# A change to a kernel

A Trainium2 kernel in raw Bass. Each change is traced through the code before it is run; then its result is given, and at the end why.

## The inputs

From the reference program:

~~~python
D_MODEL = 1024
BATCH = 1
SEQ = 256
DEPTH = 2
NORM_EPS = 1e-6
N_MOD = 6
Q_BLOCK = 128
NEG_INF = -1e30
SSD_HEADS = 16
SSD_HEAD_DIM = 64
SSD_INNER = SSD_HEADS * SSD_HEAD_DIM
SSD_STATE = 128
SSD_GROUPS = 2
SSD_CONV = 4
SSD_CONV_CH = SSD_INNER + 2 * SSD_GROUPS * SSD_STATE
SSD_CHUNK = 128
MLA_HEADS = 8
MLA_Q_RANK = 384
MLA_KV_RANK = 256
MLA_NOPE = 64
MLA_ROPE = 32
MLA_V = 64
ROPE_THETA = 10000.0
GLA_HEADS = 4
GLA_DK = 128
GLA_DV = 256
GLA_GATE_RANK = 16
GLA_GATE_NORM = 16.0
GLA_CHUNK = 64
NSA_HEADS = 8
NSA_GROUPS = 2
NSA_HEAD_DIM = 64
NSA_CMP_BLOCK = 32
NSA_CMP_STRIDE = 16
NSA_CMP_HIDDEN = 256
NSA_SEL_BLOCK = 64
NSA_N_SEL = 16
NSA_WINDOW = 512
NSA_FORCE = 1e4
FFN_HIDDEN = -(-8 * D_MODEL // (3 * 256)) * 256
L0_SIZES = (SSD_INNER, SSD_CONV_CH, SSD_HEADS, MLA_Q_RANK, MLA_KV_RANK, MLA_ROPE)
L0_IN = sum(L0_SIZES)
L0_CAT = SSD_INNER + MLA_HEADS * MLA_V
L1_IN = sum(L1_SIZES)
L1_CAT = GLA_HEADS * GLA_DV + NSA_HEADS * NSA_HEAD_DIM
DEPTH_2 = 1
def setup_inputs(seed=0):
    out = dict(first_inputs(seed))
    for name, value in second_inputs(seed + 1).items():
        if name != "x":
            out[name + "_2"] = value
    return out
def setup_inputs(seed=0):
    import zlib
    import numpy as np
    out = dict(_drawn_inputs(seed))
    spreads = {}
    factors = {'l0_conv_b': 5.803,
     'l0_d_skip': 2.888,
     'l0_q_a_norm_g': 8.0,
     'l0_kv_a_norm_g': 3.098,
     'l1_ada_b': 2.788,
     'l1_b_gk': 8.0,
     'l1_cmp_pos': 3.804,
     'norm_mix_g_2': 8.0,
     'gmlp_norm_g_2': 8.0,
     'norm_xa_g_2': 8.0,
     'norm_mem_g_2': 8.0,
     'norm_ffn_g_2': 47.104,
     'final_g_2': 32.277}
    for name, (base, spread) in spreads.items():
        noise = np.random.default_rng([zlib.crc32(name.encode()), seed]).standard_normal(out[name].shape)
        drawn = base * np.exp(spread * noise) if base else spread * noise
        out[name] = jnp.asarray(drawn.astype(out[name].dtype))
    for name, factor in factors.items():
        out[name] = (out[name] * factor).astype(out[name].dtype)
    return out
~~~

## The kernel

This version passes the check below. Parts that the changes do not touch are left out, as marked.

~~~python
from contextlib import ExitStack
import numpy as np
import concourse.bass as bass
from concourse import mybir
F32 = mybir.dt.float32
F32R = mybir.dt.float32r
I32 = mybir.dt.int32
U32 = mybir.dt.uint32
ALU = mybir.AluOpType
ACT = mybir.ActivationFunctionType
AX = mybir.AxisListType.X
T = 256
EPS = 1e-6
NEG = -1e30
LOG_SET = "natural_log_exp_and_others"
TWO_PI_INV = float(np.float32(1.0 / (2.0 * np.pi)))
MAGIC = 12582912.0
PI_A = 6.28125
PI_B = float(np.float32(2.0 * np.pi - 6.28125) - np.float32(2.0 * np.pi - 6.28125) % np.float32(2.0 ** -20))
PI_C = float(np.float32(2.0 * np.pi - 6.28125 - PI_B))
PI_SAFE = 3.1415925
NRAW = 3
SLOT = 2048
NBLK = 3
BLK = 1024
SLOT_HEAD = np.array([g * 4 + j for j in range(4) for g in range(2)])
PV = [("ada_b0", 48), ("ada_b1", 48), ("g_mix_pre0", 8), ("g_mix_post0", 8), ("g_ffn_pre0", 8), ("g_ffn_post0", 8),
      ("g_mix_pre1", 8), ("g_mix_post1", 8), ("g_ffn_pre1", 8), ("g_ffn_post1", 8), ("c", 8),
      ("conv_w", 48), ("conv_b", 12), ("dt_bias", 1), ("a_log", 1), ("d_skip", 8), ("ssm_g", 8),
      ("qa_g", 3), ("kva_g", 2), ("b_gk", 4), ("gla_g", 2), ("cmp_pos", 16), ("g_mix2", 8), ("g_xa2", 8),
      ("g_mem2", 8), ("g_ffn2", 8), ("g_final2", 8)]
KC = [("ident", 128), ("ones", 128), ("tri", 128), ("iota", 128), ("cneg", 128), ("eps", 1), ("one", 1),
      ("inv", 1), ("sgn", 1), ("j16", 16), ("ind", 8)]
NARENA = 26368
STAGES = ("pro", "proj0", "ssd", "mla", "ffn0", "mix1", "gla", "nsa", "ffn1", "mix2", "moba", "xa", "route", "gates",
          "experts")
LOADS = ("kc", "pv", "x", "rst128", "pos", *[f"ada{g}{h}" for g in range(4) for h in range(2)], "gk2", "lm", "rst64",
         "cmp_w2", "cbias", "cmask", "alibi", "cos2", "sin2", "gmlp_ws", "gmlp_bs0", "gmlp_bs1", "gmlp_g", "mem",
         "subkeys", *[f"back{q}" for q in range(1, 8)])
ALL, ROT, ACC = list(range(8)), [4, 5, 6, 7], [0, 1, 2, 3]
HALVES = list(range(16, 32)) + list(range(16))
LEVELS = (0, 32, 16, 8, 4, 2, 1)
FILLS = (2, 2, 2, 1, 1, 1, 2)
NPRE = 22
# ... lines 45 to 50 stand in the diff
def steps(i):
    n = STEP1 - STEP0
    return range((i - STEP0) * 64 // n, (i - STEP0 + 1) * 64 // n) if STEP0 <= i < STEP1 else range(0)
def offsets(spec):
    out, at = {}, 0
    for name, n in spec:
        out[name] = (at, n)
        at += n
    return out, at
class Counts:
    def __init__(self):
        self.of, self.first = {}, True
    def note(self, key, sem, n):
        if self.first:
            assert key not in self.of, key
            self.of[key] = (sem, n)
        assert self.of[key] == (sem, n), key
    def at(self, *key):
        return self.of.get(key, (None, 1)) if self.first else self.of[key]
class Done:
    def __init__(self, counts, sems):
        self.counts, self.sems = counts, sems
    def begin(self, stage):
        self.sem, self.n = self.sems[stage], 0
    def __call__(self, *keys):
        self.n += 1
        self.last = (self.sem, self.n)
        for key in keys:
            self.counts.note(key, *self.last)
        return self.sem, 1
    def mark(self, *key):
        self.counts.note(key, *self.last)
class Silent:
    def then_inc(self, sem, n):
        return self
    def wait_ge(self, sem, n):
        return self
    def issue(self, *args, **kw):
        return self
    matmul = transpose = activation = preload_act_table_set = tensor_tensor = tensor_scalar = issue
    scalar_tensor_tensor = tensor_copy = copy_predicated = tensor_reduce = reciprocal = tensor_tensor_scan = memset = issue
    stream_shuffle = max = max_index = match_replace = dma_start = issue
class Banks:
    def __init__(self, counts, tiles):
        self.counts, self.tiles, self.of = counts, tiles, {}
    def begin(self):
        self.turn, self.order, self.holds = 0, ALL, {}
    def take(self, e, *key):
        b = self.order[self.turn % len(self.order)]
        self.turn += 1
        self.hold(e, b, *key)
        return self.tiles[b]
    def hold(self, e, b, *key):
        if b in self.holds:
            e.wait_ge(*self.counts.at("out", *self.holds[b]))
        self.of[key], self.holds[b] = b, key
    def tile(self, *key):
        return self.tiles[self.of[key]] if key in self.of else self.tiles[0]
def weight_order():
    out = []
    def some(name, *which):
        out.extend((name, i) for i in which)
    def ffn(layer):
        for i in range(11):
            some(f"w_gate{layer}", i)
            some(f"w_up{layer}", i)
            if i:
                some(f"w_down{layer}", i - 1)
        some(f"w_down{layer}", 10)
    for name, n in (("w_low", 3), ("w_xbc", 6), ("w_z", 4), ("w_out0a", 1), ("w_qh", 2), ("w_kh", 2), ("w_kvv", 1)):
        some(name, *range(n))
    some("w_out0a", 1, 2, 3)
    some("w_out0b", 0, 1)
    ffn(0)
    for name, n in (("w_glr", 1), ("w_gqk", 4), ("w_gv", 4), ("w_gg", 4), ("w_ncd", 2), ("w_nq", 2), ("w_ngate", 1),
                    ("cmp_w1", 2), ("w_nks", 1)):
        some(name, *range(n))
    some("cmp_w1", 2, 3)
    for name, n in (("w_nvs", 1), ("w_out1a", 4), ("w_out1b", 2)):
        some(name, *range(n))
    ffn(1)
    for name, n in (("w_mqk", 4), ("w_gu", 2), ("w_gmv", 2), ("w_mv", 2), ("w_gab", 8), ("gmlp_proj", 2),
                    ("moba_proj", 2), ("w_out2", 4), ("xa_k", 2), ("xa_v", 1), ("xa_q", 2)):
        some(name, *range(n))
    some("xa_v", 1)
    some("xa_o", 0, 1)
    some("peer_q", *range(8))
    some("peer_down", *range(NST // 2))
    some("peer_up", *range(NST // 2))
    for i in range(NST // 2, 64):
        some("peer_down", i)
        some("peer_up", i)
    return out
WHOLE = ("w_qh", "w_kh", "w_kvv", "w_ngate", "cmp_w1")
class Weights:
    def __init__(self, counts, D, raw, whi, wlo, slots):
        self.counts, self.D, self.raw, self.whi, self.wlo, self.slots = counts, D, raw, whi, wlo, slots
        self.slabs = weight_order()
        self.slab_no = {key: n for n, key in enumerate(self.slabs)}
        self.blocks, self.block_no = [], {}
        def ahead(keys):
            for name, i in keys:
                for half in range(-(-D[name][i].shape[1] // BLK)):
                    self.block_no[name, i, half] = len(self.blocks)
                    self.blocks.append((name, i, half))
        order = [key for key in self.slabs if key[0] not in WHOLE]
        first = order.index(("peer_up", 0))
        ahead(order[:first])
        def half_slab(name, k):
            self.block_no[name, k // 2, k % 2] = len(self.blocks)
            self.blocks.append((name, k // 2, k % 2))
        for i in range(NST - 1):
            half_slab("peer_up", i)
        for i in range(NST, 128):
            half_slab("peer_down", i)
            half_slab("peer_up", i - 1)
        half_slab("peer_up", 127)
    def begin(self):
        self.at_pe, self.at_slab, self.at_hi, self.at_lo = -1, 0, 0, {"V": 0, "G": 0}
    def slab(self, n):
        name, i = self.slabs[n]
        k = n % NRAW
        return self.raw[:, k * SLOT:k * SLOT + self.D[name][i].shape[1]], (self.slots[k], 16 * (n // NRAW + 1))
    def last(self, name, i, width=128):
        at = i * width
        return self.block_no[name, at // SLOT, (at % SLOT) // BLK]
    def lo_engine(self, j):
# ... lines 178 to 184 stand in the diff
        w, ready = self.slab(self.slab_no[name, i])
        k = (j % NBLK) * BLK
        return w[:, half * BLK:half * BLK + cols], self.whi[:, k:k + cols], self.wlo[:, k:k + cols], ready
    def tile(self, e, name, i, width=128):
        at = i * width
        j = self.last(name, i, width)
        if j != self.at_pe:
            self.at_pe = j
            self.at_slab = max(self.at_slab, self.slab_no[self.blocks[j][:2]])
            e.wait_ge(*self.counts.at("lo", j))
        _, hi, lo, _ = self.parts(j)
        c = at % BLK
        return hi[:, c:c + width], lo[:, c:c + width], j if c + width == hi.shape[1] else None
    def whole(self, e, name, i):
        w, ready = self.slab(self.slab_no[name, i])
        self.at_slab = max(self.at_slab, self.slab_no[name, i])
        e.wait_ge(*ready)
        return w
    def due(self):
        return self.at_slab + 4
class Memory:
    def __init__(self, sb):
        self.arena, self.top = sb("arena", [128, NARENA]), 0
        self.raw = sb("raw", [128, NRAW * SLOT])
        self.whi, self.wlo = sb("whi", [128, NBLK * BLK], F32R), sb("wlo", [128, NBLK * BLK], F32R)
        hhi, hlo = sb("hhi", [128, 2048], F32R), sb("hlo", [128, 2048], F32R)
        chi, clo = sb("chi", [128, 2048], F32R), sb("clo", [128, 2048], F32R)
        self.pv_t, self.kc_t = sb("pv_t", [128, offsets(PV)[1]]), sb("kc_t", [128, offsets(KC)[1]])
        self.x_t, self.hT_t = sb("x_t", [128, 2048]), sb("hT_t", [128, 2048])
        self.mod_t, self.gs_t = sb("mod_t", [128, 96]), sb("gs_t", [128, 24])
        self.rs_t, self.small = sb("rs_t", [128, 1024]), sb("small", [128, 64])
        def tiles8(ap):
            return ap[:, :].rearrange("p (a t) -> p a t", a=8)
        self.hH, self.hL, self.cH, self.cL = tiles8(hhi), tiles8(hlo), tiles8(chi), tiles8(clo)
        self.hT = tiles8(self.hT_t)
        self.x, self.upd = (ap[:, :].rearrange("p (a c) -> p a c", a=2) for ap in (self.x_t, self.hT_t))
        self.rs4 = self.rs_t[:, :].rearrange("p (a t) -> p a t", a=4)
        self.silu_c, self.coef, self.gate_g = self.gs_t[:, 0:8], self.gs_t[:, 8:16], self.gs_t[:, 16:24]
        pvo, kco = offsets(PV)[0], offsets(KC)[0]
        def pv(name, i=0, n=None, rows=128):
            o, w = pvo[name]
            return self.pv_t[0:rows, o + i:o + i + (w if n is None else n)]
        def kc(name, i=0, n=None, rows=128):
            o, w = kco[name]
            return self.kc_t[0:rows, o + i:o + i + (w if n is None else n)]
        self.pv, self.kc = pv, kc
        self.ident, self.ones, self.tri, self.iota = kc("ident"), kc("ones"), kc("tri"), kc("iota")
        self.places()
    def alloc(self, n, *dims):
        ap = self.arena[:, self.top:self.top + n]
        self.top += n
        assert self.top <= NARENA, self.top
        if len(dims) == 2:
            return ap.rearrange("p (a b) -> p a b", a=dims[0])
        if len(dims) == 3:
            return ap.rearrange("p (a b c) -> p a b c", a=dims[0], b=dims[1])
        return ap
    def places(self):
        alloc = self.alloc
        self.tmp = alloc(2048, 8, T)
        self.junk = self.arena[:, 0:1024]
        self.diag = self.arena[:, 1024:1280].rearrange("p (a c) -> p a c", a=2)
        self.ada_acc, self.ada_ring = alloc(512), alloc(2048, 2, 1024)
        mark = self.top
        self.first_layer()
        self.top = mark
        self.act = alloc(1024, 4, T)
        self.top = mark
        self.second_layer()
        self.top = mark
        self.second_block()
        self.top = 0
        self.peer()
        self.top = 0
        self.top = 4096
        self.fin, self.rows_end = alloc(2048, 2, 1024), alloc(1024)
    def first_layer(self):
        alloc = self.alloc
        self.rst = alloc(T)[0:16, :]
        self.cosT, self.sinT = alloc(T), alloc(T)
# ... lines 265 to 278 left out
        self.xd, self.xdd, self.dec, self.st = alloc(2048, 2, 1024), alloc(1024), alloc(16), alloc(1024)
# ... lines 280 to 358 left out
def program(nc, D, out_dram):
    with ExitStack() as ctx:
# ... lines 361 to 370 left out
        V = Done(counts, {s: sem(f"vector_{s}") for s in STAGES})
        A = Done(counts, {s: sem(f"scalar_{s}") for s in STAGES})
        G = Done(counts, {s: sem(f"gpsimd_{s}") for s in STAGES})
# ... lines 374 to 381 left out
        net = Net(m, psum, pairs, counts, P, V, A, G, landed, ada_landed, spilled, kept, out_sent, W, banks, D, spill_dram,
# ... lines 383 to 402 left out
class Net:
    def __init__(self, m, psum, pairs, counts, P, V, A, G, landed, ada_landed, spilled, kept, out_sent, W, banks, D,
                 spill_dram, out):
        self.m, self.psum, self.pairs, self.at, self.P, self.V, self.A, self.G = m, psum, pairs, counts.at, P, V, A, G
# ... lines 407 to 497 left out
        for half in range(2):
# ... lines 499 to 574 left out
            for kt in range(nk // 128):
                e.wait_ge(*self.at("out", nm, "turn", h0, kt))
    def pe_heads(self, e, nm, qt, v_of, PT):
        self.pe_turned(e, nm, 8, 128 * (qt + 1))
        ps = self.banks.take(e, nm, "heads")
        for h in range(8):
            for kt in range(qt + 1):
                i = e.matmul(ps[64 * (h % 2):64 * (h % 2) + 64, (h // 2) * 128:(h // 2 + 1) * 128], v_of(h, kt),
                             PT[:, kt, h, :], start=kt == 0, stop=kt == qt, skip_group_check=True)
        i.then_inc(*self.P(("full", nm, "heads")))
    def pe_pro(self, e):
        m = self.m
        self.pe_norm(e, "mix0", m.x)
        for g in range(4):
            ps = self.banks.take(e, "mod", g)
            if g % 2:
                for k in range(8):
                    e.wait_ge(*self.at("scaled", g, k))
                    for j in range(4):
                        i = e.matmul(ps[:, j * 128:(j + 1) * 128], m.ada4[:, g, k // 2, (k % 2) * 512 + j * 128:
                                                                         (k % 2) * 512 + j * 128 + 128], m.ones,
                                     start=k == 0 and j == 0, stop=k == 7, skip_group_check=True)
            else:
                e.wait_ge(*self.at("summed", g))
                for j in range(4):
                    i = e.matmul(ps[:, j * 128:(j + 1) * 128], m.acc4[:, g, j * 128:(j + 1) * 128], m.ones, start=j == 0,
                                 stop=True, skip_group_check=True)
            i.then_inc(*self.P(("full", "mod", g)))
        self.P.mark("end", "pro", "P")
    def pe_proj0(self, e):
        m = self.m
        for i in range(3):
            self.pe_linear(e, "w_low", i, 8, 2, m.hH, m.hL, None if i else "mix0", eager=True)
        for i in range(6):
            self.pe_linear(e, "w_xbc", i, 8, 2, m.hH, m.hL)
            if i == 0:
                e.wait_ge(*self.at("low_squares"))
                self.pe_rstd(e, "qa", [range(0, 3)], m.tmp, lambda j: None)
                self.pe_rstd(e, "kva", [range(3, 5)], m.tmp, lambda j: None)
        e.wait_ge(*self.at("cs"))
        ps = self.banks.take(e, "dt_cs")
        for c in range(2):
            e.transpose(ps[:, 16 * c:16 * c + 16], m.dt[:, c * 128:(c + 1) * 128], m.kc("ident", 0, 16, 16))
            i = e.transpose(ps[:, 32 + 16 * c:48 + 16 * c], m.cs[:, c * 128:(c + 1) * 128], m.kc("ident", 0, 16, 16))
        i.then_inc(*self.P(("full", "dt_cs")))
    def pe_decays(self, e, h0):
        m = self.m
        ps = self.banks.take(e, "decay", h0)
        for i in range(2):
            t = e.matmul(ps[:, i * 256:(i + 1) * 256], bc(m.kc("ident", h0 + i, 1, 16), [16, 128]), m.cs, start=True,
                         stop=True, skip_group_check=True)
        t.then_inc(*self.P(("full", "decay", h0)))
    def pe_ssd(self, e):
        m = self.m
        for i in range(4):
            self.pe_linear(e, "w_z", i, 8, 2, m.hH, m.hL, eager=True)
            self.pe_decays(e, 4 * i)
            self.pe_decays(e, 4 * i + 2)
            if i < 2:
                e.wait_ge(*self.at("xc", 5))
                for j0 in range(0, 8, 4):
                    ps = self.banks.take(e, "xs", i, j0)
                    for j in range(4):
                        t = e.transpose(ps[:, j * 128:(j + 1) * 128], m.xc[:, j0 + j, i * 128:(i + 1) * 128], m.ident)
                    t.then_inc(*self.P(("full", "xs", i, j0)))
            elif i == 2:
                ps = self.banks.take(e, "b_tok")
                for g in range(2):
                    t = e.transpose(ps[:, g * 128:(g + 1) * 128], m.xc[:, 8 + g, 0:128], m.ident)
                t.then_inc(*self.P(("full", "b_tok")))
                ps = self.banks.take(e, "cb_scores")
                for c in range(2):
                    for g in range(2):
                        t = e.matmul(ps[:, (2 * c + g) * 128:(2 * c + g + 1) * 128], m.xc[:, 8 + g, c * 128:(c + 1) * 128],
                                     m.xc[:, 10 + g, c * 128:(c + 1) * 128], start=True, stop=True, skip_group_check=True)
                t.then_inc(*self.P(("full", "cb_scores")))
        e.wait_ge(*self.at("xdd"))
        e.wait_ge(*self.at("out", "b_tok"))
        for g in range(2):
            ps = self.banks.take(e, "state", g)
            e.matmul(ps[:, :], m.b_tok[:, g, :], m.xdd[:, g * 512:(g + 1) * 512], start=True, stop=True,
                     skip_group_check=True).then_inc(*self.P(("full", "state", g)))
        for i in range(0, 8, 2):
            if i % 4 == 0:
                e.wait_ge(*self.at("mixed", i // 4))
                e.wait_ge(*self.at("out", "state", i // 4))
            ps = self.banks.take(e, "y", i)
            for i2 in range(2):
                for hh in range(2):
                    h = 2 * (i + i2) + hh
                    o = ps[64 * hh:64 * hh + 64, i2 * 256:i2 * 256 + 256]
                    e.matmul(o[:, 0:128], m.xd[:, 0, 64 * h:64 * h + 64], m.E[:, 0, h, :], start=True, stop=True,
                             skip_group_check=True)
                    e.matmul(o[:, 128:256], m.xd[:, 1, 64 * h:64 * h + 64], m.E[:, 1, h, :], start=True, stop=False,
                             skip_group_check=True)
                    t = e.matmul(o[:, 128:256], m.st[:, 64 * h:64 * h + 64], m.cd[:, h, :], start=False, stop=True,
                                 skip_group_check=True)
            t.then_inc(*self.P(("full", "y", i)))
        self.P.mark("end", "ssd", "P")
    def pe_heads_in(self, e, name, i, kt, x, rows):
        w = self.W.whole(e, name, i).rearrange("p (k c) -> p k c", k=kt)
        for h0 in range(4 * i, 4 * i + 4, 2):
            ps = self.banks.take(e, name, h0)
            for h in (h0, h0 + 1):
                for k in range(kt):
                    t = e.matmul(ps[0:rows, (h - h0) * 256:(h - h0) * 256 + T], w[:, k, (h % 4) * rows:(h % 4 + 1) * rows],
                                 x[:, k, :], start=k == 0, stop=k == kt - 1, skip_group_check=True)
            keys = [("whole", name, i)] if h0 % 4 else []
            t.then_inc(*self.P(("full", name, h0), *keys))
    def pe_mla(self, e):
        m = self.m
        e.wait_ge(*self.at("low_normed"))
        for i in range(2):
            self.pe_heads_in(e, "w_qh", i, 3, m.qa, 96)
        self.pe_rstd(e, "ssm", [range(0, 4), range(4, 8)], m.tmp, lambda j: e.wait_ge(*self.at("y_square", j // 2 * 2)))
        for i in range(2):
            self.pe_heads_in(e, "w_kh", i, 2, m.kva, 64)
        w = self.W.whole(e, "w_kvv", 0).rearrange("p (k c) -> p k c", k=2)
        for tt in range(2):
            ps = self.banks.take(e, "w_kvv", tt)
            for k in range(2):
                t = e.matmul(ps[:, :], m.kva[:, k, tt * 128:(tt + 1) * 128], w[:, k, :], start=k == 0, stop=k == 1,
                             skip_group_check=True)
            keys = [("whole", "w_kvv", 0)] if tt else []
            t.then_inc(*self.P(("full", "w_kvv", tt), *keys))
        self.P.mark("mla_in", "P")
        self.banks.order = ROT
        e.wait_ge(*self.at("mla_rope"))
        e.wait_ge(*self.at("out", "w_kvv", 1))
        for qt in range(2):
            nk = 128 * (qt + 1)
            def score(out, h):
                return e.matmul(out, m.qn[0:96, h, qt * 128:(qt + 1) * 128], m.kn[0:96, h, 0:nk], start=True, stop=True,
                                skip_group_check=True)
            self.pe_scores(e, f"mla{qt}", 8, nk, score)
            self.pe_out(e, "w_out0a", range(4 * qt, 4 * qt + 4), m.cH, m.cL, qt == 0, False, "mix0_post", "ssm")
            self.pe_turn(e, f"mla{qt}", 8, nk, m.St0)
            self.pe_heads(e, f"mla{qt}", qt, lambda h, kt: m.vt0[:, kt, 64 * h:64 * h + 64], m.PT0)
        self.pe_gate_rows(e, "mix0_post", 0, 2, 0, 4)
        self.pe_heads_split(e, "mla")
        self.pe_out(e, "w_out0b", range(4), m.hH, m.hL, False, True, "mix0_post")
    def pe_heads_split(self, e, nm):
        for qt in range(2):
            e.wait_ge(*self.at("out", f"{nm}{qt}", "heads"))
    def pe_ffn0(self, e):
        self.pe_ffn(e, 0)
    def pe_ffn1(self, e):
        self.pe_ffn(e, 1)
    def pe_ffn(self, e, layer):
        m = self.m
        self.P.mark("end", f"mixer{layer}", "P")
        self.pe_norm(e, f"ffn{layer}", m.x)
        for i in range(11):
            self.pe_linear(e, f"w_gate{layer}", i, 8, 2, m.hH, m.hL, None if i else f"ffn{layer}")
            self.pe_linear(e, f"w_up{layer}", i, 8, 2, m.hH, m.hL)
            if i:
                self.pe_down(e, layer, i - 1)
        self.pe_gate_rows(e, f"ffn{layer}_post", layer, 5, *(() if layer else (1, 1)))
        self.pe_down(e, layer, 10)
    def pe_down(self, e, layer, i):
        m, nm = self.m, f"ffn{layer}_post"
        if i == 0:
            for b in ACC:
                self.banks.hold(e, b, nm, "acc", b)
        e.wait_ge(*self.at("hi", f"act{layer}", i))
        e.wait_ge(*self.at("lo", f"act{layer}", i))
# ... lines 741 to 745 left out
    def pe_mix1(self, e):
# ... lines 747 to 750 left out
        self.pe_linear(e, "w_glr", 0, 8, 1, m.hH, m.hL, "mix1")
        for i in range(4):
            self.pe_linear(e, "w_gqk", i, 8, 2, m.hH, m.hL)
            if i == 0:
                e.wait_ge(self.landed["gk2"], 16)
                e.wait_ge(*self.at("out", "w_glr", 0))
# ... lines 757 to 762 left out
    def pe_gla(self, e):
# ... lines 764 to 768 left out
        e.wait_ge(*self.at("out", "w_gqk", 3))
# ... lines 770 to 901 left out
    def pe_mix2(self, e):
# ... lines 903 to 906 left out
        for i in range(4):
            self.pe_linear(e, "w_mqk", i, 8, 2, m.hH, m.hL, None if i else "mix2")
# ... lines 909 to 925 left out
    def pe_moba(self, e):
# ... lines 927 to 947 left out
        for i in range(4):
            self.pe_linear(e, "gmlp_proj", i, 4, 2, m.cH[:, 4:8, :], m.cL[:, 4:8, :])
        self.P.mark("gates_read", "P")
        self.pe_heads_split(e, "moba")
        for i in range(4):
            self.pe_linear(e, "moba_proj", i, 4, 2, m.cH[:, 0:4, :], m.cL[:, 0:4, :])
        self.banks.order = ROT
        self.pe_out(e, "w_out2", range(4), m.hH, m.hL, True, False, "w_out2", "merged")
        self.pe_norm(e, "mem", m.mem)
        self.pe_out(e, "w_out2", range(4, 8), m.hH, m.hL, False, True, "w_out2", "merged")
    def pe_xa(self, e):
        m = self.m
        for i in range(2):
            self.pe_linear(e, "xa_k", i, 8, 2, m.cH, m.cL, None if i else "mem")
        self.pe_norm(e, "xa", m.x)
        self.pe_linear_tok(e, "xa_v", 0, 8, m.cH, m.cL)
        for i in range(2):
            self.pe_linear(e, "xa_q", i, 8, 2, m.hH, m.hL, None if i else "xa")
        e.wait_ge(*self.at("out", "xa_q", 1))
# ... lines 967 to 971 left out
        self.pe_linear_tok(e, "xa_v", 1, 8, m.cH, m.cL)
# ... lines 973 to 982 left out
        self.pe_out(e, "xa_o", range(4), m.hH, m.hL, True, True, "xa_o")
# ... lines 984 to 1007 left out
    def pe_expert_down(self, e, i):
        m = self.m
        ps = self.banks.take(e, "expert", i)
        for k in range(8):
            self.pe_mm3(e, ps[:, 0:T], self.W.tile(e, "peer_down", 8 * i + k), m.hH[:, k, :], m.hL[:, k, :], k == 0, k == 7,
# ... lines 1013 to 1067 left out
    def cut_lo(self, e, X, upto):
        who = "V" if X is self.V else "G"
# ... lines 1070 to 1079 left out
        m, V = self.m, self.V
# ... lines 1081 to 1129 left out
        m, V = self.m, self.V
# ... lines 1131 to 1149 left out
        m, V = self.m, self.V
# ... lines 1151 to 1155 left out
        m, V = self.m, self.V
# ... lines 1157 to 1160 left out
        m, V = self.m, self.V
# ... lines 1162 to 1167 left out
        m, V = self.m, self.V
# ... lines 1169 to 1189 left out
        m, V = self.m, self.V
# ... lines 1191 to 1202 left out
        m, V = self.m, self.V
# ... lines 1204 to 1241 left out
        m, V = self.m, self.V
# ... lines 1243 to 1294 left out
    def ve_proj0(self, e):
        m, V = self.m, self.V
        e.memset(m.xb[:, :, 0:3], 0.0).then_inc(*V(("xb_zero",)))
        for i in range(3):
            self.ve_linear(e, "w_low", i, 8, 2, eager=True)
            if i == 1:
                e.wait_ge(*self.at("out", "w_low", 1))
# ... lines 1302 to 1348 left out
        m, V = self.m, self.V
# ... lines 1350 to 1357 left out
    def ve_ssd(self, e):
        m, V = self.m, self.V
# ... lines 1360 to 1379 left out
        e.wait_ge(*self.at("xd", 0))
        e.tensor_tensor(out=m.xdd.rearrange("p (h d) -> p h d", d=64), in0=m.xd[:, 0, :].rearrange("p (h d) -> p h d", d=64),
# ... lines 1382 to 1401 left out
        m, V = self.m, self.V
# ... lines 1403 to 1437 left out
        m, V = self.m, self.V
# ... lines 1439 to 1461 left out
    def ve_mix1(self, e):
        m, V = self.m, self.V
# ... lines 1464 to 1467 left out
        self.ve_linear(e, "w_glr", 0, 8, 1)
        e.wait_ge(*self.at("full", "w_glr", 0))
        e.tensor_copy(m.glr, self.banks.tile("w_glr", 0)[0:16, 0:T]).then_inc(*V(("out", "w_glr", 0)))
        for i in range(4):
            self.ve_linear(e, "w_gqk", i, 8, 2)
# ... lines 1473 to 1490 left out
    def ve_gla(self, e):
        m, V = self.m, self.V
# ... lines 1493 to 1502 left out
        for lev in range(7):
# ... lines 1504 to 1520 left out
            if lev < 6:
                d4, x4, q4, k4 = (halves_of(ap, n) for ap in (m.Dl, xf, qf, kf))
                if lev == 0:
                    e.wait_ge(*self.at("out", "w_gqk", 3))
# ... lines 1525 to 1565 left out
        m, V = self.m, self.V
# ... lines 1567 to 1578 left out
        m, V = self.m, self.V
# ... lines 1580 to 1585 left out
        m, V = self.m, self.V
# ... lines 1587 to 1654 left out
    def ve_mix2(self, e):
        m, V = self.m, self.V
# ... lines 1657 to 1662 left out
        for i in range(4):
            self.ve_linear(e, "w_mqk", i, 8, 2)
            if i % 2:
                x = (m.mq, m.mk)[i // 2]
                e.wait_ge(*self.at("out", "w_mqk", i))
# ... lines 1668 to 1691 left out
        m, V = self.m, self.V
# ... lines 1693 to 1708 left out
    def ve_moba(self, e):
        m, V = self.m, self.V
# ... lines 1711 to 1723 left out
        for i in range(4):
            s = slice(2 * i, 2 * i + 2)
            self.ve_linear(e, "gmlp_proj", i, 4, 2)
            p = self.banks.tile("gmlp_proj", i)[:, :].rearrange("p (a t) -> p a t", a=2)
            e.wait_ge(*self.at("full", "gmlp_proj", i))
            e.wait_ge(*self.at("out", "w_gab", 4 + i))
            e.scalar_tensor_tensor(out=m.gb[:, s, :], in0=m.gb[:, s, :], scalar=1.0, in1=p, op0=ALU.add,
                                   op1=ALU.mult).then_inc(*V(("out", "gmlp_proj", i)))
        e.wait_ge(*V.last)
        for i in range(4):
            s = slice(2 * i, 2 * i + 2)
            self.ve_linear(e, "moba_proj", i, 4, 2)
            p = self.banks.tile("moba_proj", i)[:, :].rearrange("p (a t) -> p a t", a=2)
            e.wait_ge(*self.at("full", "moba_proj", i))
            e.scalar_tensor_tensor(out=m.ga[:, s, :], in0=m.ga[:, s, :], scalar=1.0, in1=p, op0=ALU.add,
                                   op1=ALU.mult).then_inc(*V(("out", "moba_proj", i)))
# ... lines 1740 to 1746 left out
        self.ve_out(e, "w_out2", range(4))
# ... lines 1748 to 1750 left out
        self.cut_lo(e, V, self.W.last("w_out2", 31) + 3)
        self.ve_normed(e, "mem", m.pv("g_mem2"), None, None, m.cH, m.cL)
        self.ve_out(e, "w_out2", range(4, 8))
    def ve_xa(self, e):
        m, V = self.m, self.V
        self.ve_sum(e, "w_out2", "xa")
        for i in range(2):
            self.ve_linear(e, "xa_k", i, 8, 2)
        self.cut_lo(e, V, self.W.last("xa_v", 0, 256) + 2)
        self.ve_normed(e, "xa", m.pv("g_xa2"), None, None, m.hH, m.hL)
        self.ve_linear_tok(e, "xa_v", 0, 8)
        for i in range(2):
            self.ve_linear(e, "xa_q", i, 8, 2)
        self.ve_scores(e, "xa", 8, 256, 128.0 ** -0.5, None, m.St2)
        self.ve_linear_tok(e, "xa_v", 1, 8)
# ... lines 1766 to 1768 left out
        self.ve_out(e, "xa_o", range(4), 1)
        self.ve_sum(e, "xa_o", "peer")
        V.mark("end", "xa", "V")
    def ve_top16(self, e, nm, rows, wait):
        V = self.V
# ... lines 1774 to 1789 left out
        m, V = self.m, self.V
# ... lines 1791 to 1822 left out
    def ve_block(self, e, i):
        self.cut_lo(e, self.V, self.W.last("peer_down", 8 * i))
    def ve_bits(self, e, w):
        m, V = self.m, self.V
# ... lines 1827 to 1830 left out
        m, V = self.m, self.V
# ... lines 1832 to 1842 left out
    def ve_unpack(self, e):
        m, V = self.m, self.V
# ... lines 1845 to 1855 left out
        self.ve_block(e, VLO0)
# ... lines 1857 to 1865 left out
        self.ve_block(e, VLO0 + 1)
        self.ve_bits(e, 0)
        self.ve_block(e, VLO0 + 2)
        e.wait_ge(*V.last)
        self.ve_pick(e, 0, 0)
        self.ve_block(e, VLO0 + 3)
        self.ve_bits(e, 1)
        self.ve_block(e, VLO0 + 4)
        e.wait_ge(*V.last)
        self.ve_pick(e, 1, 0)
        self.ve_block(e, VLO0 + 5)
        for b in range(1, 4):
# ... lines 1878 to 1880 left out
            if b < 3:
                self.ve_block(e, VLO0 + 5 + b)
# ... lines 1883 to 1889 left out
        self.ve_cuts(e, "peer_down", 8 * STEP0 - 1)
    def ve_gates(self, e):
        m, V = self.m, self.V
# ... lines 1893 to 1899 left out
        for i in range(STEP0, NST):
            for n in steps(i):
                self.ve_one_hots(e, n)
            self.ve_cuts(e, "peer_down", 8 * i + 7)
    def ve_one_hots(self, e, n):
        m, V = self.m, self.V
# ... lines 1906 to 1916 left out
        m, V = self.m, self.V
# ... lines 1918 to 1939 left out
    def ve_experts(self, e):
        m, V = self.m, self.V
        self.ve_weigh(e, 0)
        for i in range(128):
            if i + 1 >= NST and i < 127:
                self.ve_cuts(e, "peer_down", 8 * (i + 2) - 1)
# ... lines 1946 to 2024 left out
    def se_x_square(self, e, nm, src, tt, half, at=48):
# ... lines 2026 to 2040 left out
    def se_norm(self, e, nm, src, at=48):
# ... lines 2042 to 2062 left out
        for half in range(2):
# ... lines 2064 to 2108 left out
    def se_proj0(self, e):
        m, A = self.m, self.A
        self.se_linear(e, "w_low", 0, 8, 2, m.qa[:, 0:2, :])
        self.se_linear(e, "w_low", 1, 8, 2)
        p = self.banks.tile("w_low", 1)[:, :].rearrange("p (a t) -> p a t", a=2)
        e.wait_ge(*self.at("full", "w_low", 1))
        e.activation(m.qa[:, 2:3, :], p[:, 0:1, :], ACT.Copy, scale=1.0).then_inc(*A())
        e.activation(m.kp, p[:, 1, :], ACT.Copy, scale=1.0).then_inc(*A(("out", "w_low", 1)))
        self.se_linear(e, "w_low", 2, 8, 2, m.kva)
# ... lines 2118 to 2227 left out
    def se_mix1(self, e):
# ... lines 2229 to 2231 left out
        self.se_normed(e, "mix1", m.coef, m.mod(1, 0), m.hH, "w_glr")
        for eng in "PVG":
            e.wait_ge(*self.at("end", "ffn0", eng))
        self.se_linear(e, "w_glr", 0, 8, 1)
        for i in range(4):
            self.se_linear(e, "w_gqk", i, 8, 2, (m.gq, m.gk)[i // 2][:, 2 * (i % 2):2 * (i % 2) + 2, :],
# ... lines 2238 to 2322 left out
    def se_mix2(self, e):
        m, A = self.m, self.A
        A.mark("end", "ffn1", "A")
        self.se_normed(e, "mix2", m.pv("g_mix2"), None, m.hH, "w_mqk")
        for eng in "PVG":
            e.wait_ge(*self.at("end", "ffn1", eng))
        for i in range(4):
            self.se_linear(e, "w_mqk", i, 8, 2, (m.mq, m.mk)[i // 2][:, 2 * (i % 2):2 * (i % 2) + 2, :])
# ... lines 2331 to 2344 left out
    def se_moba(self, e):
# ... lines 2346 to 2359 left out
        for i in range(4):
            self.se_linear(e, "gmlp_proj", i, 4, 2)
        for i in range(4):
            s = slice(2 * i, 2 * i + 2)
            self.se_linear(e, "moba_proj", i, 4, 2)
# ... lines 2365 to 2369 left out
        self.se_out(e, "w_out2", range(4))
# ... lines 2371 to 2373 left out
        self.cut_hi(e, self.W.last("w_out2", 31) + 3)
        self.se_normed(e, "mem", m.pv("g_mem2"), None, m.cH)
        self.se_out(e, "w_out2", range(4, 8))
    def se_xa(self, e):
        m, A = self.m, self.A
        self.se_norm(e, "xa", "w_out2")
        for i in range(2):
            self.se_linear(e, "xa_k", i, 8, 2, m.mq[:, 2 * i:2 * i + 2, :])
        self.cut_hi(e, self.W.last("xa_v", 0, 256) + 2)
        self.se_normed(e, "xa", m.pv("g_xa2"), None, m.hH)
        self.se_linear_tok(e, "xa_v", 0, 8, m.vt2[:, :, 0:256])
        for i in range(2):
            self.se_linear(e, "xa_q", i, 8, 2, m.mk[:, 2 * i:2 * i + 2, :])
        self.se_scores(e, "xa", 8, 256, m.St2)
        self.se_linear_tok(e, "xa_v", 1, 8, m.vt2[:, :, 256:512])
# ... lines 2389 to 2391 left out
        self.se_out(e, "xa_o", range(4), 1)
        self.se_norm(e, "peer", "xa_o")
# ... lines 2394 to 2420 left out
    def se_expert_down(self, e, i):
        m = self.m
        self.se_cuts(e, "peer_down", 8 * i + 7)
# ... lines 2424 to 2452 left out
    def gpsimd(self, e):
        e.wait_ge(self.landed["kc"], 16)
        e.wait_ge(self.landed["pv"], 16)
        for stage, run in (("pro", self.ge_pro), ("proj0", self.ge_proj0), ("ssd", self.ge_ssd), ("mla", self.ge_mla),
# ... lines 2457 to 2459 left out
            self.G.begin(stage)
            run(e)
    def ge_cuts(self, e, name, last, width=128):
        self.cut_lo(e, self.G, self.W.last(name, last, width) + 2)
    def ge_normed(self, e, nm, out, H, L):
        for j in range(1, 8, 2):
            e.wait_ge(*self.at("hi", nm, j))
            e.wait_ge(*self.at("whole", nm, j))
            e.tensor_tensor(out=L[:, j, :], in0=out[:, j, :], in1=H[:, j, :].bitcast(F32), op=ALU.subtract).then_inc(
                *self.G(("lo", nm, j)))
    def ge_split(self, e, nm, x):
        m = self.m
        for j in range(8):
            e.wait_ge(*self.at("hi", nm, j))
            e.tensor_tensor(out=m.cL[:, j, :], in0=x[:, j, :], in1=m.cH[:, j, :].bitcast(F32), op=ALU.subtract).then_inc(
                *self.G(("lo", nm, j)))
    def ge_pro(self, e):
        m = self.m
        self.cut_lo(e, self.G, 2)
# ... lines 2479 to 2481 left out
    def ge_proj0(self, e):
        self.ge_cuts(e, "w_low", 47)
        self.ge_cuts(e, "w_xbc", 95)
    def ge_ssd(self, e):
        m = self.m
        for i in range(4):
            self.ge_cuts(e, "w_z", 16 * i + 15)
            if i < 2:
                e.wait_ge(*self.at("out", "xs", i, 4))
                e.wait_ge(*self.at("out", "dt_cs"))
                e.tensor_tensor(out=m.xd[:, i, :].rearrange("p (h d) -> p h d", d=64),
                                in0=m.xs_tok[:, i, :].rearrange("p (h d) -> p h d", d=64),
                                in1=bc(m.dt_tok[:, i, :].unsqueeze(2), [128, 16, 64]), op=ALU.mult).then_inc(
                                    *self.G(("xd", i)))
# ... lines 2496 to 2507 left out
    def ge_ffn(self, e, layer):
        m = self.m
        self.G.mark("end", f"mixer{layer}", "G")
        self.cut_lo(e, self.G, self.W.last(f"w_gate{layer}", 0) + 2)
# ... lines 2512 to 2518 left out
    def ge_mix1(self, e):
        m = self.m
        self.G.mark("end", "ffn0", "G")
        self.cut_lo(e, self.G, self.W.last("w_glr", 0) + 2)
        self.ge_normed(e, "mix1", m.hT, m.hH, m.hL)
        self.G.mark("end", "mix1_split", "G")
        self.ge_cuts(e, "w_glr", 7)
        self.ge_cuts(e, "w_gqk", 63)
# ... lines 2527 to 2537 left out
        for at in (0, 2, 4, 6):
            self.ge_cuts(e, "w_out1a", 8 * (at + 2) - 1)
        self.ge_cuts(e, "w_out1b", 31)
    def ge_mix2(self, e):
        m = self.m
        self.G.mark("end", "ffn1", "G")
        self.cut_lo(e, self.G, self.W.last("w_mqk", 0) + 2)
        self.ge_cuts(e, "w_mqk", 63)
        self.ge_cuts(e, "w_gu", 31)
        self.ge_cuts(e, "w_gmv", 15, 256)
    def ge_moba(self, e):
# ... lines 2549 to 2551 left out
        self.ge_cuts(e, "gmlp_proj", 31)
        self.ge_cuts(e, "moba_proj", 31)
        self.ge_cuts(e, "w_out2", 31)
        self.cut_lo(e, self.G, self.W.last("w_out2", 31) + 3)
        self.ge_cuts(e, "w_out2", 63)
    def ge_xa(self, e):
        m = self.m
        self.ge_cuts(e, "xa_k", 31)
        self.cut_lo(e, self.G, self.W.last("xa_v", 0, 256) + 2)
        self.ge_cuts(e, "xa_v", 7, 256)
        self.ge_cuts(e, "xa_q", 31)
        self.ge_cuts(e, "xa_v", 15, 256)
        self.ge_cuts(e, "xa_o", 31)
        self.G.mark("end", "xa", "G")
    def ge_route(self, e):
        m = self.m
        self.cut_lo(e, self.G, self.W.last("peer_q", 0) + 2)
        self.ge_cuts(e, "peer_q", 127)
        self.ge_cuts(e, "peer_down", 8 * NPRE - 1)
    def ge_gates(self, e):
        self.ge_cuts(e, "peer_down", 8 * NST - 1)
    def ge_experts(self, e):
        self.ge_cuts(e, "peer_up", 8 * 128 - 1)
    def sync(self, e):
# ... lines 2576 to 2589 left out
        for n, (name, i) in enumerate(self.W.slabs):
# ... lines 2591 to 2612 left out
            if n >= NRAW:
# ... lines 2614 to 2616 left out
                else:
                    for half in range(-(-D[old][i_old].shape[1] // BLK)):
                        e.wait_ge(*self.at("lo", self.W.block_no[old, i_old, half]))
# ... lines 2620 to 2630 left out
    def sp_gla(self, e):
# ... lines 2632 to 2635 left out
        e.wait_ge(*self.at("end", "mix1_split", "G"))
# ... lines 2637 to 2726 left out
    half = 32
# ... lines 2728 to 2734 left out
def layout(I):
    I = {k: np.asarray(v) for k, v in I.items()}
# ... lines 2737 to 2767 left out
    D["w_low"] = tiles(np.concatenate([qa, dt, zero(48), kpe, zero(32), kva], 1))
# ... lines 2769 to 2774 left out
    D["w_gqk"] = tiles(np.concatenate([gq, gk], 1))
    D["w_gv"], D["w_glr"], D["w_gg"] = tiles(gv, 256), tiles(np.concatenate([glr, zero(112)], 1)), tiles(gg)
# ... lines 2777 to 2790 left out
    D["w_mqk"] = tiles(np.concatenate([mq, mk], 1))
# ... lines 2792 to 2797 left out
    D["moba_proj"], D["gmlp_proj"] = tiles(I["moba_w_proj_2"][0]), tiles(I["gmlp_w_proj_2"][0])
    D["w_out2"] = by_rows(I["w_out_2"][0])
    D["xa_q"] = tiles(I["xa_w_q_2"][0])
    xk, xv = np.split(I["xa_w_kv_2"][0], 2, 1)
    D["xa_k"], D["xa_v"] = tiles(xk), tiles(xv, 256)
    D["xa_o"] = by_rows(I["xa_w_o_2"][0])
# ... lines 2804 to 2806 left out
    D["peer_down"] = c(wd.transpose(1, 4, 2, 3, 0)).reshape(64, 128, 2048)
# ... lines 2808 to 2825 left out
~~~

## The check

Each version is built for the chip and then run in the instruction-level simulator with its race detector on. The run must end, and the outputs must be finite and agree with the reference within bounds. A version can fail by a data race, a semaphore race, a deadlock, NaN or inf, wrong values, a read of memory that it has not written, or a refusal by the build. The simulator fills memory that was never written with NaN and refuses most reads of bytes that still belong to an earlier tile.

## Change 1, to the kernel above

~~~diff
--- before.py
+++ after.py
@@ -45,6 +45,8 @@
 NST = 72
 STEP0, STEP1 = 18, 68
 VLO0 = 10
+FIRST = (("w_low", 0, 0), ("w_low", 0, 1), ("w_low", 1, 0), ("w_glr", 0, 0), ("w_gqk", 0, 0), ("w_gqk", 0, 1),
+         ("w_mqk", 0, 0), ("w_mqk", 0, 1), ("w_mqk", 1, 0))
 FREE = {1: 5, 2: 21, 3: 15, 4: 31, 5: 47, 6: 63, 7: 79}
 BACK = {8: (1, 0), 10: (1, 1), 25: (2, 0), 27: (2, 1), 31: (3, 0), 34: (3, 1), 37: (4, 0), 40: (4, 1), 52: (5, 0),
         55: (5, 1), 68: (6, 0), 71: (6, 1), 84: (7, 0), 87: (7, 1)}
@@ -178,7 +180,11 @@
         name, i, half = self.blocks[j]
         if name[:6] in ("w_gate", "w_up0", "w_up1", "w_down"):
             return ("V", "G")[j % 2]
-        return "V" if name[:5] == "peer_" and j >= self.block_no["peer_down", VLO0 // 2, VLO0 % 2] else "G"
+        if name[:5] == "peer_":
+            return "V" if j >= self.block_no["peer_down", VLO0 // 2, VLO0 % 2] else "G"
+        if name in ("gmlp_proj", "moba_proj", "w_out2", "xa_k", "xa_v", "xa_q", "xa_o"):
+            return "G"
+        return "G" if (name, i, half) in FIRST else "V"
     def parts(self, j):
         name, i, half = self.blocks[j]
         cols = min(BLK, self.D[name][i].shape[1] - half * BLK)
~~~

### Trace

1. The diff has two hunks.
- Hunk 1 adds the constant `FIRST`, nine (name, slab, half) keys: three from `w_low`, one from `w_glr`, two from `w_gqk`, three from `w_mqk`.
- Hunk 2 alters `lo_engine`. `peer_` names keep the old test. Seven names (`gmlp_proj`, `moba_proj`, `w_out2`, `xa_k`, `xa_v`, `xa_q`, `xa_o`) are given to "G". Any other block is "G" if its key is in `FIRST`, else "V". No shape or buffer is added. Affected are `wlo` (3 slots of 1024), its readers, and the V and G semaphore counts.

2. What moves: formerly every non-FFN, non-peer block was "G". Now `w_low` from (1,1) on, `w_xbc`, `w_z`, `w_out0a`, `w_out0b`, most of `w_gqk`, `w_gv`, `w_gg`, the NSA weights, `w_out1a/b`, the rest of `w_mqk`, and `w_gu`, `w_gmv`, `w_mv`, `w_gab` go to V. FFN blocks still alternate by `j % 2`. For peer blocks the threshold expression is unchanged.

3. Does `FIRST` match what G cuts early? `ge_pro` calls `self.cut_lo(e, self.G, 2)`, blocks 0, 1, 2. `w_low` has 384+16+48+32+32+256 = 768 columns, so three slabs of 2048 and six blocks; blocks 0 to 2 are (0,0), (0,1), (1,0), the three keys. `ge_mix1` cuts to `last("w_glr", 0) + 2`. `w_glr` is 16+112 columns, one block, so the range ends at `w_gqk` (0,1): the keys again. `ge_mix2` cuts to `last("w_mqk", 0) + 2`, which is (0,0), (0,1), (1,0): the keys again. These are one ring of three slots, filled while V is busy with the norm.

4. Is a `wlo` slot overwritten too early when the owner changes? Block 3, `w_low` (1,1), goes into slot 0, previously block 0 by G, now by V. PE reads block 0 only after `e.wait_ge(*self.counts.at("lo", j))`, so a V write that waits for PE's release of block 0 also follows G's write. The cut body is left out, but V and G already alternate on these slots in the FFN and in `peer_down`, so the handover is keyed by block and not by engine.

5. Does the refill of `raw` follow the moved cuts? The sync loop waits `self.at("lo", self.W.block_no[old, i_old, half])` for each half. That key resolves to whichever engine noted it, so a slab split between G (1,0) and V (1,1) is waited for on both semaphores.

6. Does V issue a cut for every moved block, before V waits on a result of it? If none did, `Counts.at` would fail on the missing key in its second pass. `ve_proj0`: `self.ve_linear(e, "w_low", i, 8, 2, eager=True)` precedes `e.wait_ge(*self.at("out", "w_low", 1))`. `ve_mix1`: `ve_linear` of `w_glr` precedes the wait on its `full`, and the `w_gqk` loop runs 0 to 3. `ve_mix2`: `ve_linear(e, "w_mqk", i, 8, 2)` precedes `out`, `w_mqk`, 1 and 3. These calls take the same (k, n) arguments as PE's. That `ve_linear` itself cuts is in lines left out, but FFN blocks owned by V need it.

7. The gap: `ve_ssd`, the MLA, GLA and NSA parts, and the loops for `w_gab` and `w_gu` are mostly left out. A wait there on a later PE result before the cut would close a cycle. The printed `ve_moba` has `self.cut_lo(e, V, self.W.last("w_out2", 31) + 3)` for a V that owns nothing in that range, so the V stream carries cuts independent of ownership.

8. G after the change: its `ge_cuts` calls over moved names find nothing to cut under those names. In `ge_ssd` the product `xd` still waits on `out`, `xs` and `dt_cs`. V's `xdd` waits `xd`, 0.

9. Do counts drift? More V increments shift `V.last` to later instructions on the same queue; waiting on a later count still covers the earlier one. `Done` renumbers both passes alike. Legality: the subtraction of SBUF operands is already run on V for FFN blocks.

10. Weighing: no fault follows from the printed lines. The riskiest new access is V's write of `w_low` (1,1) into slot 0 after G's block 0, closed by PE's `lo` wait and the per-block release. The remaining risk is a V wait placed ahead of a cut in the omitted stages, a deadlock. The forecast is a pass.

Verdict before the run: it passes the check (chance of passing: 71 in 100).

### Result

The version failed with a data race.

~~~text
RaceCondition: Single-core race (core 0)
READ(arena) without proper synchronization with prior op WRITE(arena) which is Pool instruction #14, but this READ is only synchronized with Pool instructions through #13.
Prior Instruction I-21997 :  PL TensorTensor wait:S[vector_proj0]>=107 out=[dt.float32@arena_set+23120:[[26368, 128], [1, 1024]]] in=[dt.float32@arena_set+13056:[[26368, 128], [1, 1024]], dt.float32@arena_set+19216:[[26368, 128], [1, 16], [0, 64]]] op=AluOpType.mult  update:S[gpsimd_ssd]++1
Current Instruction I-942 :  PE Matmult out=[dt.float32@ps4_set+128:[[512, 64], [1, 128]]] in=[dt.float32@arena_set+16128:[[26368, 128], [1, 128]], dt.float32@arena_set+23120:[[26368, 128], [1, 64]]] start_tensor_calc=True stop_tensor_calc=False tile_size=(128, 64) tile_position=(0, 0) 
~~~

## Trying a fix

Pool instruction #14 (`I-21997`) multiplies into arena 23120, 1024 wide, and increments `gpsimd_ssd`: it is `("xd", 1)` in `ge_ssd`. The PE read `I-942`, 64 wide at 23120, output at `ps4` column 128, start without stop, is `m.xd[:, 1, 64 * h:...]` in `pe_ssd`. PE waits for `xdd`, whose V product waits, of Pool's results, only for `("xd", 0)`, likely #13. No printed PE wait names `("xd", 1)`. Before the change the `w_z` slabs 2 and 3 were cut by G after #14, so PE's `lo` waits covered it. The final return of `lo_engine` moves them to V and removes that cover. PE needs its own wait for `("xd", 1)` before the `y` matmuls. Beside `xdd` it covers every chunk 1 read. No other printed stage shows an uncovered Pool product.

~~~diff
--- before.py
+++ after.py
@@ -656,4 +656,5 @@
                 t.then_inc(*self.P(("full", "cb_scores")))
         e.wait_ge(*self.at("xdd"))
+        e.wait_ge(*self.at("xd", 1))
         e.wait_ge(*self.at("out", "b_tok"))
         for g in range(2):
~~~

The new wait orders all chunk 1 `y` matmuls after Pool's second product. It closes no cycle: that product needs `xs` of chunk 1 and `dt_cs`, both of whose PE transposes precede the wait, and V's `xdd` does not need it. No count or space changes. The remaining risk is another Pool result in the left-out MLA, GLA or NSA lines that was also covered only by G's later cuts; this race could have hidden it. Chance of passing: 66 in 100.

The patched version passed the check.

The run confirms that a PE wait for `("xd", 1)` removes the race, and the check finds no further fault; the patched version was not run on a chip. The patch cures the fault and keeps the whole change. It also holds the `state` matmuls, which read `b_tok` and `xdd` but not `xd`; before the "y" loop would do. "`w_z` slabs 2 and 3 were cut by G after #14" is false of slab 2: at i = 1 the `+ 2` cuts it first.

## Why change 1 failed

A read of bytes that another engine wrote needs a wait, of its own or through another engine's, that covers the last write of those bytes. The deciding rule comes from the message. In the passing kernel the cover was incidental: at i = 2 Pool cut the last `w_z` slab after its second product, on one stage semaphore, and PE waited for those cuts. The body of `cut_lo` is left out, so that each cut raises that semaphore is inferred from `ge_cuts` passing `self.G` and from PE's wait on `lo`. On a chip too nothing orders the pair: the Trainium skill's architecture page calls unsynchronised access to the same memory a real hazard.

The trace in hindsight. Step 8 went wrong. It saw that Pool's `ge_cuts` "find nothing to cut", then followed only "V's `xdd` waits `xd`, 0", and never asked who waits for `("xd", 1)`. It treated the lost cuts as idle work.

Listing the readers of `m.xd` in the printed `pe_ssd` shows both halves read in the "y" loop, where the explicit waits after the `w_z` loop are on `xdd`, `b_tok`, `mixed` and `state` only. Setting each against the write it covers leaves half 1 without a wait of its own.

Step 7 placed the remaining risk in deadlock, and step 10 ranked V's write to slot 0 as riskiest; neither is where the run failed. Step 9 weighed only the increments that V gains and not those that Pool loses, and step 10's "no fault follows from the printed lines" is false. Step 4 says that V and G alternate in `peer_down`; by `lo_engine` they hand over there once, at block (5, 0), which does not bear on this race. The recounts of steps 3 and 4 (six `w_low` blocks, block 3 in slot 0) hold.

To carry over. When work moves from one engine to another, list the waits that went on the old engine's later increments, and for each of that engine's remaining writes check that every reader is still ordered after it, by its own wait or through another engine's.
